# A change to a kernel

A Trainium2 kernel in raw Bass. Each change is traced through the code before it is run; then its result is given, and at the end why.

## The inputs

From the reference program:

~~~python
D_MODEL = 1024
BATCH = 1
SEQ = 512
DEPTH = 1
HGRN_EXPAND = 128
HGRN_WIDTH = D_MODEL
HGRN_HEADS = HGRN_WIDTH // HGRN_EXPAND
HGRN_HEAD_V = HGRN_WIDTH // HGRN_HEADS
HGRN_CHUNK = 16
POOL_WINDOWS = (2, 4, 8, 16)
POOL_GROUPS = len(POOL_WINDOWS)
POOL_WIDTH = D_MODEL
POOL_GROUP_DIM = POOL_WIDTH // POOL_GROUPS
D_FF = 4 * D_MODEL
IN_COLS = 4 * HGRN_WIDTH + POOL_WIDTH + 2 * D_MODEL
DEEPNORM_ALPHA = (2.0 * DEPTH) ** 0.25
DEEPNORM_BETA = (8.0 * DEPTH) ** -0.25
LN_EPS = 1e-5
RMS_EPS = 1e-6
DEPTH_2 = 2
HEAD_DIM = 64
FOX_HEADS = 8
RET_HEADS = 8
FOX_WIDTH = FOX_HEADS * HEAD_DIM
RET_WIDTH = RET_HEADS * HEAD_DIM
EVEN_MIX_WIDTH = FOX_WIDTH + RET_WIDTH
FOX_Q_BLOCK = 128
RET_CHUNK = 128
EVEN_SIZES = (FOX_WIDTH, FOX_WIDTH, FOX_WIDTH, FOX_HEADS, RET_WIDTH, RET_WIDTH, RET_WIDTH, EVEN_MIX_WIDTH)
EVEN_IN = sum(EVEN_SIZES)
EVEN_SPLITS = tuple(int(v) for v in np.cumsum(EVEN_SIZES)[:-1])
NSA_HEADS = 16
NSA_KV_GROUPS = 4
N_BRANCH = 3
CMP_BLOCK = 32
def setup_inputs(seed=0):
    out = dict(first_inputs(seed))
    for name, value in second_inputs(seed + 1).items():
        if name != "x":
            out[name + "_2"] = value
    return out
def setup_inputs(seed=0):
    import zlib
    import numpy as np
    out = dict(_drawn_inputs(seed))
    spreads = {}
    factors = {'lb_logits': 5.079,
     'hgrn_norm_g': 6.294,
     'pool_scale': 3.667,
     'even_b_f_2': 41.875,
     'even_gn_g_2': 2.906,
     'odd_norm_g_2': 3.447,
     'odd_b_gate_2': 7.003,
     'odd_pe_k_2': 8.0,
     'odd_pe_v_2': 3.591}
    for name, (base, spread) in spreads.items():
        noise = np.random.default_rng([zlib.crc32(name.encode()), seed]).standard_normal(out[name].shape)
        drawn = base * np.exp(spread * noise) if base else spread * noise
        out[name] = __import__('jax').numpy.asarray(drawn.astype(out[name].dtype))
    for name, factor in factors.items():
        out[name] = (out[name] * factor).astype(out[name].dtype)
    return out
~~~

## The kernel

This version passes the check below. Parts that the changes do not touch are left out, as marked.

~~~python
from contextlib import ExitStack
import numpy as np
import concourse.bass as bass
from concourse import mybir
F32 = mybir.dt.float32
U32 = mybir.dt.uint32
F16 = mybir.dt.float16
BF16 = mybir.dt.bfloat16
ALU = mybir.AluOpType
ACT = mybir.ActivationFunctionType
AX_X = mybir.AxisListType.X
RMAX = bass.bass_isa.ReduceOp.max
P = 128
SEQ = 512
DM = 1024
TT = SEQ // P
KC = DM // P
SLOTW = 256
# ... lines 19 to 27 left out
HD = 64
NH = 16
NG = 4
NC = 31
# ... lines 32 to 86 left out
    both = np.stack([up, dn])
# ... lines 88 to 96 left out
def build(nc, a, out):
# ... lines 98 to 100 left out
    with ctx:
# ... lines 102 to 108 left out
        slab = [sb(f"slab{i}", [P, 8, SEQ]) for i in range(6)]
        side = sb("side", [P, 18, SEQ])
        res = side[:, 0:8, :].rearrange("p (t h) n -> p t (h n)", t=TT)
        scr = sb("scr", [P, 6, SEQ])
        ident = sb("ident", [P, P])
        ones = sb("ones", [P, P])
        half_mean = sb("half_mean", [P, P])
        tril = sb("tril", [P, P])
# ... lines 117 to 124 left out
        gng = sb("gng", [P, 4])
# ... lines 126 to 137 left out
        bank = ctx.enter_context(nc.psum_tensor("bank", [P, 8, SEQ], F32))
        ps = [bank[:, i, :] for i in range(8)]
        SA, SB = ps[0:4], ps[4:8]
# ... lines 141 to 256 left out
        dve_chain = sem("dve_chain")
        S = {}
# ... lines 259 to 278 left out
        def s_(name):
            if name in counted:
                return counted[name][0]
            if name not in S:
                S[name] = sem(name)
            return S[name]
        def n_(name, n):
            return n + (counted[name][1] if name in counted else 0)
        def counter():
            counts = {}
            def own(s):
                counts[s] = counts.get(s, 0) + 1
                return counts[s]
# ... lines 292 to 321 left out
        ohalves = {"o1": halves(slab[0][:, :, :]), "oe": halves(slab[2][:, :, :]), "oo": halves(slab[1][:, :, :])}
        def out_made(name, n):
            return s_("out_low"), 8 * OUTS.index(name) + n
# ... lines 325 to 331 left out
        vtok = bytok(vslab)
        prob = slab[0]
        normed = bytok(slab[5])
# ... lines 335 to 371 left out
        class Att:
            def __init__(self, name, heads, branches):
                self.name, self.heads, self.branches = name, heads, branches
                self.steps = [(m, b, parts) for m in range(heads // 2) for b in range(branches) for parts in TILES]
            def q(self, h, t):
                r = h % 2 * HD
                return slab[0][r:r + HD, h // 2, t * P:(t + 1) * P]
            def k(self, h, b, n):
                r = h % 2 * HD
                if self.name == "fox":
                    return slab[0][r:r + HD, 4 + h // 2, 0:n]
                return kdup[b][r:r + HD, h // 4, 0:n]
            def v(self, h, b, j):
                c = h * HD if self.name == "fox" else b * 256 + h // 4 * HD
                return vtok[:, j, c:c + HD]
            def bias(self, m, e, n):
                r = slice(e * HD, e * HD + HD)
                if self.name == "fox":
                    return sel[r, m, :], frow_high[r, 0:n]
                return pick[r, m, :], slope_row[r, 0:n]
            def y(self, m):
                return slab[5][:, m, :]
        FOX, NSA = Att("fox", 8, 1), Att("nsa", NH, 2)
        for x, each in (("sc", 1), ("dm", 1), ("ex", 1), ("pn", 2), ("tp0", 1), ("tp1", 1), ("te0", 1), ("te1", 1), ("pv", 1), ("y", 0)):
            both = sem("att_" + x)
            counted["fox_" + x] = both, 0
            counted["nsa_" + x] = both, each * len(FOX.steps) or FOX.heads // 2
        SCORE_SLOTS, PROB_SLOTS, TURNED_SLOTS = 2, 4, 4
        TURN_LAG, VALUE_LAG = 3, 4
        TPB = ps[4:6]
        OB = ps[6:8]
        def scores(i, e):
            return bank[:, 2 * (i % SCORE_SLOTS) + e, :]
        def probs(i, e, w):
            slot = 2 * (i % PROB_SLOTS) + e
            return scr[:, slot, 0:w] if slot < 6 else side[:, (10, 17)[e], 0:w]
# ... lines 408 to 410 left out
            c = 4 * (i % 4) + 2 * part
            return x[:, c:c + 2] if e is None else x[:, c + e:c + e + 1]
        RET_GROUPS = ((0,), (1, 3), (2,))
        RET_AT = {0: 0, 1: 512, 3: 896, 2: 1024}
# ... lines 415 to 420 stand in the diff
        def ret_weights(m, e, j):
            return ret_buffer(m)[:, e, RET_AT[j]:RET_AT[j] + (TT - j) * P]
        gates_flat = gates[:, :, :].rearrange("p t n -> p (t n)")
        def by_rows(x):
# ... lines 425 to 427 left out
        own_place = {
            slot_at("qf", 0): (by_rows(slab[1][:, 2:6, :]), f16_rows(slab[1][:, 6:8, :])),
            slot_at("qf", 1): (by_rows(slab[3][:, 0:4, :]), f16_rows(slab[3][:, 4:6, :])),
# ... lines 431 to 450 left out
        def second_of(key):
            return slot_at("vc", 0) if key == "kc" else slot_at("kf", 0) if key == "qf" else slot_at(key, 1)
# ... lines 453 to 493 left out
        def _(pool):
            def load_gain(name):
                dst, src = gain[name]
                pool.dma_start(dst, src.to_broadcast([P, DM]).rearrange("p (a n) -> p a n", a=2)).then_inc(s_(name + "_gain"), 16)
            for n in range(NSPLIT):
# ... lines 499 to 530 left out
                if n == split_index("vf", 0):
                    pool.wait_ge(s_("qf_mm"), n_("qf_mm", 4))
                    pool.dma_start(slab[3][:, :, :], cd["decay"].rearrange("p (l n) -> p l n", l=8)).then_inc(s_("decay_in"), 16)
# ... lines 534 to 540 left out
                if n == split_index("oe", 2):
                    pool.wait_ge(s_("fox_pv"), len(FOX.steps))
# ... lines 543 to 559 left out
        def _(pe):
# ... lines 561 to 652 left out
            def tok_and_norm(name, src, banks, norm, nsrc, nbanks, lag, key, fbanks, late, nlate=1, between=None):
# ... lines 654 to 673 left out
                def projected(s, w, part):
                    pe.wait_ge(s_(norm + "_ev"), n_(norm + "_ev", part.stop // HD))
# ... lines 676 to 705 left out
            def hgrn_scores(h):
                b = h % 2
                K = [kT[:, h, :]] + [side[:, 9 * b + 1 + i, :] for i in range(4)]
# ... lines 709 to 731 left out
            def hgrn_pv(h):
# ... lines 733 to 736 left out
                for j in range(TT):
                    mm = pe.matmul(SB[0][:, j * P:], vtok[:, j, h * P:(h + 1) * P],
                                   prob[:, 4 * (h % 2) + j, j * P:], start=j == 0, stop=j == TT - 1)
                mm.then_inc(s_("hg_pv"), 1)
            def hgrn_ss(h):
# ... lines 742 to 744 left out
                pe.matmul(SB[1][:, :], ones[:, :], scr[:, 3 + h % 2, :], start=True, stop=True).then_inc(s_("hg_ss"), 1)
            def attention(A):
                n, steps, N = A.name, A.steps, len(A.steps)
                for i in range(N + VALUE_LAG):
                    if i == 0:
                        gate = {"fox": "ze", "nsa": "zo"}[n]
                        pe.wait_ge(s_(gate + "_ev"), n_(gate + "_ev", 6))
                    if i == 1:
                        if n == "fox":
# ... lines 754 to 759 left out
                    if i == VALUE_LAG and n == "nsa":
                        pe.wait_ge(s_("ct_ev"), 16)
                    if i < N:
                        m, b, parts = steps[i]
# ... lines 764 to 767 left out
                            for e in range(2):
                                rows, row = A.bias(m, e, w)
                                pe.matmul(scores(i, e)[:, c:c + w], rows, row, start=c == 0, stop=False)
                        for t, c in parts:
                            w = (t + 1) * P
# ... lines 773 to 778 stand in the diff
                            pe.wait_ge(s_(n + "_pn"), n_(n + "_pn", 2 * s + e + 1))
                            if s >= 1:
                                pe.wait_ge(s_(n + f"_te{e}"), n_(n + f"_te{e}", s))
                            for j in range(width(steps[s][2]) // P):
                                mm = pe.transpose(TPB[e][:, j * P:(j + 1) * P], probs(s, e, SEQ)[:, j * P:(j + 1) * P], ident[:, :])
                            mm.then_inc(s_(n + f"_tp{e}"), 1)
                    if i >= VALUE_LAG:
                        s = i - VALUE_LAG
                        m, b, parts = steps[s]
                        ob = [OB[m % 2][e * HD:e * HD + HD, :] for e in range(2)]
                        first = b == 0 and parts == TILES[0]
                        if first:
                            if m >= 2:
                                pe.wait_ge(s_(n + "_y"), n_(n + "_y", m - 1))
                            if n == "nsa":
                                for e in range(2):
                                    pe.matmul(ob[e], vcmp[m // 4][:, m // 2 * HD:(m // 2 + 1) * HD], pcmp(2 * m + e), start=True, stop=True, skip_group_check=True)
                        for e in range(2):
                            pe.wait_ge(s_(n + f"_te{e}"), n_(n + f"_te{e}", s + 1))
                        for t, c in parts:
                            for j in range(t + 1):
                                for e in range(2):
                                    mm = pe.matmul(ob[e][:, t * P:(t + 1) * P], A.v(2 * m + e, b, j), turned_probs(s, e)[:, c + j * P:c + (j + 1) * P],
# ... lines 802 to 844 stand in the diff
                    pe.wait_ge(s_("blocks"), 2 * x + 2)
                for k in range(KC):
                    c = KC * i + k
                    mm = pe.matmul(hidden_of(x), blocks[x][:, c * NG * NC:(c + 1) * NG * NC], w[:, k, :],
# ... lines 849 to 856 left out
            def second_layer(x):
# ... lines 858 to 860 left out
                if x == 0:
                    for o in range(2):
                        for m in range(2):
                            mm = pe.matmul(SA[2][o * HD:o * HD + HD, 0:NG * NC], w2[0][:, m, :], hid[0][:, m, :],
                                           start=m == 0, stop=m == 1)
                else:
                    for g in range(NG):
                        for m in range(2):
                            mm = pe.matmul(SA[3][0:NC, g * HD:(g + 1) * HD], hid[1][:, m, g * NC:(g + 1) * NC], w2[1][:, m, :],
                                           start=m == 0, stop=m == 1)
                mm.then_inc(s_("cmp_mm"), 1)
            def compressed_scores(g):
# ... lines 873 to 877 left out
                for hg in range(4):
                    h = 4 * g + hg
                    r = h % 2 * HD
                    for t in range(TT):
                        c = (hg // 2 * TT + t) * NC
                        mm = pe.matmul(SA[2 + hg % 2][:, c:c + NC], NSA.q(h, t), kcmp[r:r + HD, g * NC:(g + 1) * NC],
# ... lines 884 to 968 left out
            feat("wa", 8, ghalves, ps, late=(s_("gated"), 8), nlate=2, between=lambda: hgrn_ss(HEADS_H - 1),
                 before={7: lambda: pe.wait_ge(s_("ga_ev"), n_("ga_ev", 8))})
            pe.wait_ge(*out_made("o1", 6))
            tok_and_norm("o1", ohalves["o1"], SA, "ln1", res, SB, 1, "up0", SA, out_made("o1", 8), nlate=2)
            for i, (kind, b) in enumerate(MLP):
# ... lines 974 to 983 left out
            tok_and_norm("dn3", hidden(3)[1], SB, "rms_e", normed, SA, 2, "qf", SB, None)
# ... lines 985 to 995 left out
            tok("vr", 2, xhalves, SB)
            pe.wait_ge(s_("kr_ev"), n_("kr_ev", 4))
            feat("ze", 8, xhalves, SA)
            pe.wait_ge(s_("vr_ev"), n_("vr_ev", 8))
# ... lines 1000 to 1010 stand in the diff
            feat("ks", 2, xhalves, SA)
            first_layer(0, 0)
            pe.wait_ge(s_("vc_ev"), n_("vc_ev", 2))
            pe.wait_ge(s_("vc_half"), 2)
# ... lines 1015 to 1018 left out
            tok("vs", 1, xhalves, VBANKS[0], between=lambda: turn_hidden(0))
# ... lines 1020 to 1039 left out
            pe.wait_ge(*out_made("oo", 7))
            tok_and_norm("oo", ohalves["oo"], SA, None, None, None, 0, None, None, out_made("oo", 8))
            assert sum(taken.values()) == len(stream)
        @block.scalar
        def _(act):
            own = counter()
            def ev(name, n, dst, func=ACT.Copy, bank=None, **kw):
# ... lines 1047 to 1049 left out
            def root(name, kind, t):
# ... lines 1051 to 1125 left out
            for t in (2, 3):
                act.wait_ge(x_in[t], 16)
                act.activation(scr[:, 0:2, :].rearrange("p a n -> p (a n)"), res[:, t, :], ACT.Abs, accum_out=xmax[:, t:t + 1]).then_inc(act_chain, 1)
# ... lines 1129 to 1166 left out
            for m in range(8):
# ... lines 1168 to 1172 left out
                act.activation(scr[:, m % 2, :], SA[m % 4][:, :], ACT.Sigmoid, scale=undo("q", m // 2)).then_inc(s_("q_sg"), 1)
# ... lines 1174 to 1181 left out
            def gate_exps(h):
                act.wait_ge(s_("hg_G"), h + 1)
                act.activation(scr[:, 2, :], scr[:, 1, :], ACT.Exp).then_inc(s_("hg_e"), 1)
                act.activation(scr[:, 0, :], scr[:, 1, :], ACT.Exp, scale=-1.0).then_inc(s_("hg_e"), 1)
# ... lines 1186 to 1200 left out
            def hgrn_gates(h):
# ... lines 1202 to 1204 left out
                if h >= 2:
# ... lines 1206 to 1208 left out
                    act.activation(scr[:, 5, :], SB[1][:, :], ACT.Ln, bias=eps[:, 1:2], scale=1.0 / P).then_inc(s_("hg_ln"), 1)
                if h < HEADS_H:
                    gate_exps(h)
                if h >= 2:
                    act.wait_ge(s_("hg_ln"), h - 1)
                    act.activation(scr[:, 5, :], scr[:, 5, :], ACT.Exp, scale=-0.5).then_inc(s_("hg_rs"), 1)
            def hgrn_copies(h):
# ... lines 1216 to 1221 left out
                act.activation(diag(prob[0:64, p0:p0 + 4, :].rearrange("p j n -> p (j n)"), 64, 64), SA[r % 4][0:64, :].rearrange("p (j n) -> p j n", j=4)[:, :, 64:P],
                               ACT.Copy).then_inc(s_("hg_eva"), 1)
# ... lines 1224 to 1227 left out
                act.activation(prob[:, p0 + 2, 3 * P:4 * P], bank[:, 3 * P:4 * P], ACT.Copy).then_inc(s_("hg_eva"), 1)
                act.wait_ge(s_("hg_eva"), own(s_("hg_eva")))
                act.wait_ge(s_("hg_lvl"), r + 3)
                act.activation(prob[:, p0 + 1, 2 * P:4 * P], SA[(r + 2) % 4][:, 0:2 * P], ACT.Copy).then_inc(s_("hg_eva"), 1)
                act.wait_ge(s_("hg_eva"), own(s_("hg_eva")))
            def hgrn_square(h):
# ... lines 1234 to 1236 left out
                act.activation(scr[:, 3 + h % 2, :], SB[0][:, :], ACT.Square).then_inc(s_("hg_sq"), 1)
                act.wait_ge(s_("hg_sq"), own(s_("hg_sq")))
            first_og = first_slot("og")
            for h in range(HEADS_H + 2):
# ... lines 1241 to 1258 left out
                if h >= 2:
                    act.wait_ge(s_("gate_x"), h - 1)
                    act.activation(ghalves[0][:, h - 2, :], qT[:, h - 2, :], ACT.Copy, scale=xsc[:, 1:2]).then_inc(s_("gate_high"), 1)
            size_of(slot_at("wa", 2))
            high(slot_at("wa", 2))
            def out_high(name, m, x, made, count):
                if m == 0:
                    act.wait_ge(s_("out_scale"), OUTS.index(name) + 1)
                act.wait_ge(s_(made), n_(made, count))
                act.activation(ohalves[name][0][:, m, :], x, ACT.Copy, scale=xsc[:, out_column(name)]).then_inc(s_("out_high"), 1)
# ... lines 1269 to 1288 left out
            for t in range(TT):
                act.activation(res[:, t, :], res[:, t, :], ACT.Copy, scale=ALPHA).then_inc(s_("res_scaled"), 1)
            def hidden_high(b, q):
# ... lines 1292 to 1296 left out
                act.activation(high_half[:, rows, :], x[:, rows, :], ACT.Copy, scale=xsc[:, HIDDEN + b:HIDDEN + b + 1]).then_inc(s_("hid_high"), 1)
# ... lines 1298 to 1343 left out
            for n in range(8):
# ... lines 1345 to 1347 left out
                ev("vf", n, vtok[:, t, s * SLOTW:(s + 1) * SLOTW], bank=SB[n % 4][:, 0:SLOTW], scale=undo("vf", s))
# ... lines 1349 to 1352 left out
            ins = act.activation(frow[0], SA[0][0:8, :], ACT.Identity, bias=bf_[:, 0:1], scale=undo("fl", 0)[0:8, :])
            ins.then_inc(s_("fl_ev"), 1)
# ... lines 1355 to 1369 left out
            for n in range(8):
# ... lines 1371 to 1373 left out
                ev("vr", n, vtok[:, t, 512 + s * SLOTW:512 + (s + 1) * SLOTW], bank=SB[n % 4][:, 0:SLOTW], scale=undo("vr", s))
                if t == 3:
                    following("vr", s)
            for m in range(8):
# ... lines 1378 to 1382 left out
                act.activation(scr[:, m % 2, :], SA[m % 4][:, :], ACT.Sigmoid, scale=undo("ze", m // 2)).then_inc(s_("ze_sg"), 1)
                act.wait_ge(s_("ze_sg"), own(s_("ze_sg")))
                if m % 2 == 0:
                    following("ze", m // 2)
            def attention(A):
# ... lines 1388 to 1395 stand in the diff
                        s = i - TURN_LAG
                        w = width(steps[s][2])
                        if s >= TURNED_SLOTS:
                            act.wait_ge(s_(n + "_pv"), n_(n + "_pv", s - TURNED_SLOTS + 1))
                        for e in range(2):
                            act.wait_ge(s_(n + f"_tp{e}"), n_(n + f"_tp{e}", s + 1))
                            act.activation(turned_probs(s, e)[:, 0:w], TPB[e][:, 0:w], ACT.Copy).then_inc(s_(n + f"_te{e}"), 1)
                    if i < N:
                        parts = steps[i][2]
                        act.wait_ge(s_(n + "_dm"), n_(n + "_dm", i + 1))
                        for e in range(2):
                            if i >= PROB_SLOTS:
                                act.wait_ge(s_(n + f"_tp{e}"), n_(n + f"_tp{e}", i - PROB_SLOTS + 1))
                            for part, (t, c) in enumerate(parts):
                                cc = slice(c, c + (t + 1) * P)
                                ins = act.activation(probs(i, e, SEQ)[:, cc], scores(i, e)[:, cc], ACT.Exp, scale=-1.0,
                                                     bias=pair_stat(tmin, i, part, e), accum_out=pair_stat(tsum, i, part, e))
                        ins.then_inc(s_(n + "_ex"), 1)
                    if i == 1 and n == "nsa":
                        compressed_copy(7)
            act.preload_act_table_set(LN_EXP)
            act.wait_ge(s_("ze_ev"), n_("ze_ev", 8))
# ... lines 1418 to 1437 stand in the diff
                    act.wait_ge(s_("yr"), m - 1)
                root = scr[:, 3 + 2 * (m % 2), :]
                act.activation(root, ps[7][:, :], ACT.Ln, bias=eps[:, 2:3]).then_inc(s_("rt_ln"), 1)
                act.wait_ge(s_("rt_ln"), own(s_("rt_ln")))
                act.activation(root, root, ACT.Exp, scale=-0.5).then_inc(s_("rt_rs"), 1)
# ... lines 1443 to 1456 stand in the diff
            out_slots("oe")
            act.preload_act_table_set(SQRT)
            norms(None, "rms_o", SB, "kc", x="oe_x")
            def block_rows(x, name, m):
                act.wait_ge(s_(name + "_mm"), n_(name + "_mm", m + 1))
                rows = (SA, SB)[x][m][0:HD, :]
                act.activation(a2[x][0:HD, 2 * m, :], rows, ACT.Copy, scale=undo(name, 0)[0:HD, :])
                act.activation(a2[x][HD:P, 2 * m, 0:SEQ - 1], rows[:, 1:SEQ], ACT.Copy, scale=undo(name, 0)[0:HD, :]).then_inc(s_(name + "_ev"), 1)
                act.wait_ge(s_(name + "_ev"), own(s_(name + "_ev")))
            def keys_twice(x, name, m):
                act.wait_ge(s_(name + "_mm"), n_(name + "_mm", m + 1))
                rows = (SA, SB)[x][m][0:HD, :]
                act.activation(kdup[x][0:HD, 2 * m, :], rows, ACT.Copy, scale=undo(name, 0)[0:HD, :])
                act.activation(kdup[x][HD:P, 2 * m, :], rows, ACT.Copy, scale=undo(name, 0)[0:HD, :]).then_inc(s_(name + "_ev"), 1)
# ... lines 1471 to 1476 left out
            def hidden_copy(x):
                act.wait_ge(s_("cmp_t"), x + 1)
                act.activation(hid[x].rearrange("p m n -> p (m n)"), hidden_turned(x), ACT.Copy).then_inc(s_("hid_there"), 1)
# ... lines 1480 to 1484 left out
            def compressed_copy(piece):
                for n in (2 * piece, 2 * piece + 1):
                    act.wait_ge(s_("ct_mm"), n + 1)
                    act.activation(pcmp(n), SB[2 + n % 2][0:NC, :], ACT.Copy).then_inc(s_("ct_ev"), 1)
                    act.wait_ge(s_("ct_ev"), own(s_("ct_ev")))
            period("kc")
            following("kc")
            for m in range(2):
                block_rows(0, "kc", m)
# ... lines 1494 to 1513 left out
            act.activation(kcmp, SA[2][:, 0:NG * NC], ACT.Copy).then_inc(s_("cmp_ev"), 1)
# ... lines 1515 to 1523 left out
            for m in range(8):
# ... lines 1525 to 1537 left out
                if m == 1:
                    period("gl")
                    act.wait_ge(s_("cmp_mm"), 2)
                    for half in vcmp:
                        ins = act.activation(half, SA[3][0:NC, 0:256], ACT.Copy)
                    ins.then_inc(s_("cmp_ev"), 1)
                    act.wait_ge(s_("cmp_ev"), own(s_("cmp_ev")))
                    following("gl")
            for m in range(8):
# ... lines 1547 to 1551 left out
                act.activation(scr[:, m % 2, :], ZBANKS[m % 4][:, :], ACT.Sigmoid, scale=undo("zo", m // 2)).then_inc(s_("zo_sg"), 1)
# ... lines 1553 to 1565 left out
        def _(dve):
# ... lines 1567 to 1583 left out
            def out_low(name, m, x):
                dve.wait_ge(s_("out_high"), 8 * OUTS.index(name) + m + 1)
                dve.scalar_tensor_tensor(ohalves[name][1][:, m, :], x, xsc[:, out_column(name)], ohalves[name][0][:, m, :],
                                         ALU.mult, ALU.subtract).then_inc(s_("out_low"), 1)
# ... lines 1588 to 1606 left out
            def gated_scale(name):
                c, first = out_column(name), split_index(name, 0)
                dve.wait_ge(s_("out_all"), OUTS.index(name) + 1)
                if name == "oe":
                    dve.scalar_tensor_tensor(xexp[:, c], obound[:, 2:3], float(HD) ** 0.5, obound[:, 1:2], ALU.mult, ALU.max).then_inc(dve_chain, 1)
# ... lines 1612 to 1702 left out
            def add(name, n, s, t, banks, alpha):
                dve.wait_ge(s_(name + "_mm"), n_(name + "_mm", n + 1))
                r = res[:, t, s * SLOTW:(s + 1) * SLOTW]
                if name in SPLIT:
                    ins = dve.scalar_tensor_tensor(r, banks[n % 4][:, 0:SLOTW], undo(name, s), r, ALU.mult, ALU.add)
                else:
                    ins = dve.scalar_tensor_tensor(r, r, alpha, banks[n % 4][:, 0:SLOTW], ALU.mult, ALU.add)
                ins.then_inc(s_(name + "_ev"), 1)
# ... lines 1711 to 1893 left out
            def hgrn_levels(h):
                b = h % 2
                K = [kT[:, h, :]] + [side[:, 9 * b + 1 + i, :] for i in range(4)]
# ... lines 1897 to 1913 left out
                dve.tensor_tensor(K[0], K[0], scr[:, 0, :], ALU.mult).then_inc(s_("hg_lv"), 1)
# ... lines 1915 to 1928 left out
                for l in range(1, 4):
# ... lines 1930 to 1935 left out
                    if l < 3:
                        dve.tensor_tensor(by(Q[l + 1], n), by(Q[l], n), wide(mulq[:, l, 0:n], n, w), ALU.mult)
                        ins = dve.tensor_tensor(by(K[l + 1], n), by(K[l], n), wide(mulk[:, l, 0:n], n, w), ALU.mult)
                    else:
                        dve.tensor_tensor(by(Q[4], 4)[:, 2:4, :], by(Q[3], 4)[:, 2:4, :], wide(mulq[:, 3, 2:4], 2, w), ALU.mult)
                        ins = dve.tensor_tensor(by(K[4], 4)[:, 0:2, :], by(K[3], 4)[:, 0:2, :], wide(mulk[:, 3, 0:2], 2, w), ALU.mult)
                    ins.then_inc(s_("hg_lv"), 1)
            def hgrn_cumulate(h):
# ... lines 1944 to 1946 left out
                dve.tensor_tensor_scan(scr[:, 1, :], segment[:, :], scr[:, 0, :], 0.0, ALU.mult, ALU.add).then_inc(dve_chain, 1)
                dve.wait_ge(dve_chain, own(dve_chain))
                G = scr[:, 1, :].rearrange("p (s w) -> p s w", w=CH)
                dve.tensor_copy(segdec[:, 0, :], G[:, :, CH - 1]).then_inc(dve_chain, 1)
                dve.wait_ge(dve_chain, own(dve_chain))
                pairs = G.rearrange("p (i o) w -> p i o w", o=2)[:, :, 0, :]
                ends = segdec[:, 0, :].rearrange("p (i o) -> p i o", o=2)[:, :, 0]
                dve.tensor_tensor(pairs, pairs, ends.unsqueeze(2).to_broadcast([P, 16, CH]), ALU.subtract).then_inc(s_("hg_G"), 1)
# ... lines 1955 to 2016 left out
            for m in range(8):
# ... lines 2018 to 2021 left out
                dve.scalar_tensor_tensor(kT[:, m, :], ps[m][:, :], undo("wa", m // 2), kT[:, m, :], ALU.mult, ALU.mult).then_inc(dve_chain, 1)
# ... lines 2023 to 2039 left out
            for i, (kind, b) in enumerate(MLP):
                split_behind = {1: 0, 2: 1, 4: 2, 6: 3}.get(i)
                if kind == "up":
                    if split_behind is not None:
                        hidden_scale(split_behind)
                    for m in range(8):
# ... lines 2046 to 2052 left out
                        dve.tensor_tensor(hidden(b)[0][:, m, :], scr[:, m % 2, :], scr[:, m % 2, :], ALU.mult).then_inc(s_(f"hid{b}"), 1)
# ... lines 2054 to 2091 left out
            for part, (whole, rest) in enumerate(((frow[1], frow[0]), (frow[0], frow[2]))):
# ... lines 2093 to 2101 left out
            def silu(name, dst, banks, behind=None, last_after=True):
                for m in range(8):
# ... lines 2104 to 2106 left out
                    dve.scalar_tensor_tensor(dst[:, m, :], banks[m % 4][:, :], undo(name, m // 2), scr[:, m % 2, :], ALU.mult,
# ... lines 2108 to 2112 left out
            dve.tensor_reduce(xmax[:, 1:2], vtok[:, :, 0:512], mybir.AxisListType.XY, ALU.max, apply_absolute_value=True)
            dve.tensor_reduce(xmax[:, 2:3], gng[:, :], AX_X, ALU.max, apply_absolute_value=True)
            def bound_behind(name, row):
                dve.wait_ge(s_(name + "_ev"), n_(name + "_ev", row + 1))
                gate_bound(name, slab[5], row)
            def centre(s):
                dve.wait_ge(s_("vr_ev"), n_("vr_ev", TT * (s + 1)))
                v = vtok[:, :, 512 + s * SLOTW:512 + (s + 1) * SLOTW].rearrange("p t (h d) -> p t h d", d=HD)
# ... lines 2121 to 2123 left out
                dve.scalar_tensor_tensor(v, sums.unsqueeze(3).to_broadcast([P, TT, 4, HD]), -1.0 / HD, v, ALU.mult,
# ... lines 2125 to 2127 left out
            with_each[0] = lambda: centre(0)
            with_each[2] = lambda: (bound_behind("ze", 1), centre(1))
            with_each[6] = lambda: (bound_behind("ze", 5), bound_behind("ze", 6), after("ze", 3))
            silu("ze", slab[5], SA, with_each, last_after=False)
            def attention(A):
# ... lines 2133 to 2140 stand in the diff
                        out_low(name, lows[i], A.y(lows[i]))
                    if i < N:
                        dve.wait_ge(s_(n + "_sc"), n_(n + "_sc", i + 1))
                        for t, c in steps[i][2]:
                            last = bank[:, 2 * (i % SCORE_SLOTS):2 * (i % SCORE_SLOTS) + 2, c + t * P:c + (t + 1) * P]
                            ins = dve.tensor_tensor(last, last, future[:, :].unsqueeze(1).to_broadcast([P, 2, P]), ALU.add)
                        ins.then_inc(dve_chain, 1)
                        dve.wait_ge(dve_chain, own(dve_chain))
                        for part, (t, c) in enumerate(steps[i][2]):
                            ins = dve.tensor_reduce(pair_stat(tmin, i, part), bank[:, 2 * (i % SCORE_SLOTS):2 * (i % SCORE_SLOTS) + 2, c:c + (t + 1) * P],
                                                    AX_X, ALU.min)
                        ins.then_inc(s_(n + "_dm"), 1)
                    if 1 <= i < N + 1:
                        s = i - 1
                        dve.wait_ge(s_(n + "_ex"), n_(n + "_ex", s + 1))
                        m, b, parts = steps[s]
                        c = 4 * (s % 4)
                        cols_of = slice(c, c + 2 * len(parts))
                        dve.reciprocal(trec[:, cols_of], tsum[:, cols_of]).then_inc(dve_chain, 1)
                        dve.wait_ge(dve_chain, own(dve_chain))
                        for e in range(2):
                            h = 2 * m + e
                            for part, (t, c) in enumerate(parts):
                                pr = probs(s, e, SEQ)[:, c:c + (t + 1) * P]
                                if n == "fox":
                                    ins = dve.tensor_scalar(pr, pr, pair_stat(trec, s, part, e), None, ALU.mult)
                                else:
                                    ins = dve.tensor_scalar(pr, pr, pair_stat(trec, s, part, e), gates[:, t, 3 * h + 1 + b:3 * h + 2 + b],
                                                            ALU.mult, ALU.mult)
                            ins.then_inc(s_(n + "_pn"), 1)
                    if i == 1:
# ... lines 2172 to 2178 stand in the diff
                dve.wait_ge(s_(n + "_pv"), n_(n + "_pv", len(TILES) * A.branches * (m + 1)))
# ... lines 2180 to 2211 stand in the diff
            def add_positions(x, name):
                for m in range(2):
                    g = slice(2 * m, 2 * m + 2)
                    dve.wait_ge(s_(name + "_ev"), n_(name + "_ev", m + 1))
                    dve.wait_ge(s_(name + "_half"), m + 1)
# ... lines 2217 to 2225 left out
            def second_half(x, name, dst, m, shift):
                dve.wait_ge(s_(name + "_mm"), n_(name + "_mm", m + 1))
                rows = (SA, SB)[x][m][HD:P, :]
                dve.tensor_scalar(dst[0:HD, 2 * m + 1, :], rows, undo(name, 0)[HD:P, :], None, ALU.mult)
                dve.tensor_scalar(dst[HD:P, 2 * m + 1, 0:SEQ - shift], rows[:, shift:SEQ], undo(name, 0)[HD:P, :], None, ALU.mult)                    .then_inc(s_(name + "_half"), 1)
            after("kc")
            for m in range(2):
                second_half(0, "kc", a2[0], m, 1)
            dve.wait_ge(s_("nsa_in"), NSA_IN)
            add_positions(0, "kc")
# ... lines 2236 to 2258 left out
            dve.scalar_tensor_tensor(gates[:, :, :], SA[0].rearrange("p (t n) -> p t n", t=TT)[:, :, 0:48], undo("gl", 0),
                                     bgate[:, :].unsqueeze(1).to_broadcast([P, TT, 48]), ALU.mult, ALU.add).then_inc(s_("gl_ev"), 1)
            dve.wait_ge(s_("gl_ev"), own(s_("gl_ev")))
            after("gl")
            def compressed_start(g):
# ... lines 2264 to 2280 left out
                dve.tensor_tensor(x3, x3, mn.unsqueeze(2).to_broadcast([P, 16, NC]), ALU.subtract).then_inc(s_("cs_d"), 1)
                dve.wait_ge(s_("cs_d"), own(s_("cs_d")))
            def compressed_end(g):
# ... lines 2284 to 2294 left out
                dve.tensor_tensor(x3, x3, rc.unsqueeze(2).to_broadcast([P, 16, NC]), ALU.mult).then_inc(dve_chain, 1)
                dve.wait_ge(dve_chain, own(dve_chain))
                x4 = csc[b].rearrange("p (h n) -> p h n", h=4)
                dve.tensor_tensor(x4, x4, cmask.unsqueeze(1).to_broadcast([P, 4, TT * NC]), ALU.mult).then_inc(s_("cs_p"), 1)
# ... lines 2299 to 2343 left out
~~~

## The check

Each version is built for the chip and then run in the instruction-level simulator with its race detector on. The run must end, and the outputs must be finite and agree with the reference within bounds. A version can fail by a data race, a semaphore race, a deadlock, NaN or inf, wrong values, a read of memory that it has not written, or a refusal by the build. The simulator fills memory that was never written with NaN and refuses most reads of bytes that still belong to an earlier tile. The race detector takes semaphore waits and drains, with what follows from them, as order. Queue order serves between TensorE's matmuls and transposes, except in the row-tile case below; on another engine it does not order a compute instruction's write after an earlier compute instruction's read, whatever the distance. It also counts as data races, when nothing orders them, two engines on one PSUM bank and 32-partition quadrant, reads included; two matmuls from different row tiles of one tiling mode into one bank and quadrant; and two Pool instructions in which different Q7 cores both read or both write the same 16 partitions, the cores being counted from each operand's start partition. A wait on an engine's compute instruction covers its earlier compute instructions. Most reads of SBUF or PSUM bytes last written under another tensor's name are refused, padding included.

## Change 1, to the kernel above

~~~diff
--- before.py
+++ after.py
@@ -415,6 +415,8 @@
         def ret_scores(e, j):
             c = 3 * P if j == 3 else 0
             return bank[:, 2 * RET_GROUPS.index((j,) if j % 2 == 0 else (1, 3)) + e, c:c + (TT - j) * P]
+        def ret_out(m):
+            return ps[4 if m == 3 else 6]
         def ret_buffer(m):
             rows = slab[0][:, 3:8, :] if m % 2 else xT[:, 0:5, :]
             return rows.rearrange("p a n -> p (a n)").rearrange("p (e n) -> p e n", e=2)
@@ -773,6 +775,15 @@
                             for e in range(2):
                                 mm = pe.matmul(scores(i, e)[:, c:c + w], A.q(2 * m + e, t), A.k(2 * m + e, b, w), start=False, stop=t == parts[-1][0])
                         mm.then_inc(s_(n + "_sc"), 1)
+                    if n == "fox" and i == N:
+                        pe.wait_ge(s_("fox_ex"), n_("fox_ex", N - 1))
+                        pair_scores(0, 0)
+                    if n == "fox" and i == N + VALUE_LAG - 1:
+                        pe.wait_ge(s_("fox_ex"), n_("fox_ex", N))
+                        pair_scores(0, 1)
+                        for e in range(2):
+                            pe.wait_ge(s_(f"fox_te{e}"), n_(f"fox_te{e}", N))
+                        pair_scores(0, 2)
                     if TURN_LAG <= i < N + TURN_LAG:
                         s = i - TURN_LAG
                         for e in range(2):
@@ -802,43 +813,48 @@
                                                    start=n == "fox" and first and j == 0, stop=True,
                                                    skip_group_check=True)
                         mm.then_inc(s_(n + "_pv"), 1)
+            def pair_scores(m, group):
+                if m >= 1:
+                    pe.wait_ge(s_("rt_ea"), 3 * (m - 1) + group + 1)
+                for j in RET_GROUPS[group]:
+                    for e in range(2):
+                        r = slice(e * HD, e * HD + HD)
+                        mm = pe.matmul(ret_scores(e, j), slab[1][r, 4 + m, j * P:(j + 1) * P], slab[1][r, m, j * P:],
+                                       start=True, stop=True)
+                mm.then_inc(s_("rt_sc"), 1)
+            def pair_variances(m):
+                pe.wait_ge(s_("rt_sq"), m + 1)
+                if m == 0:
+                    pe.wait_ge(s_("fox_y"), 4)
+                if m >= 1:
+                    pe.wait_ge(s_("rt_ln"), m)
+                pe.matmul(ps[7][:, :], half_mean[:, :], scr[:, 2, :], start=True, stop=True).then_inc(s_("rt_var"), 1)
             def retention():
-                def pair_scores(m):
-                    for group, js in enumerate(RET_GROUPS):
-                        if m >= 1:
-                            pe.wait_ge(s_("rt_ea"), 3 * (m - 1) + group + 1)
-                        for j in js:
-                            for e in range(2):
-                                r = slice(e * HD, e * HD + HD)
-                                mm = pe.matmul(ret_scores(e, j), slab[1][r, 4 + m, j * P:(j + 1) * P], slab[1][r, m, j * P:],
-                                               start=True, stop=True)
-                        mm.then_inc(s_("rt_sc"), 1)
                 def values(m):
-                    pe.wait_ge(s_("rt_ed"), 3 * m + 3)
+                    pe.wait_ge(s_("rt_ea"), 3 * m + 3)
                     if m == 0:
                         pe.wait_ge(s_("vr_centred"), 2)
-                    if m >= 1:
+                        pe.wait_ge(s_("fox_y"), 3)
+                    if 1 <= m < 3:
                         pe.wait_ge(s_("rt_sq"), m)
                         pe.wait_ge(s_("rt_oc"), m)
                     for j in range(TT):
                         for e in range(2):
                             h = 2 * m + e
-                            mm = pe.matmul(ps[6][e * HD:e * HD + HD, j * P:], vtok[:, j, 512 + h * HD:512 + (h + 1) * HD],
+                            mm = pe.matmul(ret_out(m)[e * HD:e * HD + HD, j * P:], vtok[:, j, 512 + h * HD:512 + (h + 1) * HD],
                                            ret_weights(m, e, j), start=j == 0, stop=j == TT - 1)
                     mm.then_inc(s_("rt_pv"), 1)
-                def variances(m):
-                    pe.wait_ge(s_("rt_sq"), m + 1)
-                    if m >= 1:
-                        pe.wait_ge(s_("rt_ln"), m)
-                    pe.matmul(ps[7][:, :], half_mean[:, :], scr[:, 2, :], start=True, stop=True).then_inc(s_("rt_var"), 1)
-                for m in range(5):
+                for m in range(1, 5):
                     if m < 4:
-                        pair_scores(m)
-                    if m >= 2:
-                        variances(m - 2)
-                    if m >= 1:
-                        values(m - 1)
-                variances(3)
+                        for group in range(3):
+                            pair_scores(m, group)
+                    if 2 <= m < 4:
+                        pair_variances(m - 2)
+                    values(m - 1)
+                pair_variances(2)
+            def last_variance():
+                pair_variances(3)
+                pe.wait_ge(s_("rt_oc"), 4)
             def first_layer(x, i):
                 w = slot(("ck", "cv")[x] + str(i))
                 if i == 0:
@@ -1000,11 +1016,11 @@
             pe.wait_ge(s_("frow_both"), 16 * 5)
             pe.wait_ge(s_("decay_in"), 32)
             attention(FOX)
-            pe.wait_ge(s_("fox_y"), 4)
             retention()
             pe.wait_ge(s_("rt_ea"), 12)
             pe.wait_ge(*out_made("oe", 6))
-            tok_and_norm("oe", ohalves["oe"], SA, "rms_o", normed, SB, 1, "kc", SA, out_made("oe", 8), nlate=2)
+            tok_and_norm("oe", ohalves["oe"], SA, "rms_o", normed, SB, 1, "kc", SA, out_made("oe", 8), nlate=2,
+                         between=last_variance)
             feat("vc", 2, xhalves, SB)
             pe.wait_ge(s_("kc_ev"), n_("kc_ev", 2))
             pe.wait_ge(s_("kc_half"), 2)
@@ -1388,8 +1404,8 @@
                 n, steps, N = A.name, A.steps, len(A.steps)
                 per, pairs = len(TILES) * A.branches, A.heads // 2
                 name = {"fox": "oe", "nsa": "oo"}[n]
-                highs = {VALUE_LAG + per * (m + 1) + 1: m for m in range(pairs)}
-                for i in range(max(highs) + 1):
+                highs = {VALUE_LAG + per * (m + 1) + 1: m for m in range(pairs - (n == "fox"))}
+                for i in range(N + VALUE_LAG + 2):
                     if i in highs:
                         out_high(name, highs[i], A.y(highs[i]), n + "_y", highs[i] + 1)
                     if TURN_LAG <= i < N + TURN_LAG:
@@ -1418,20 +1434,16 @@
             attention(FOX)
             def ret_copies(m):
                 for group, js in enumerate(RET_GROUPS):
-                    act.wait_ge(s_("rt_sc"), 3 * m + group + 1)
-                    if m >= 2:
-                        act.wait_ge(s_("rt_pv"), m - 1)
-                    w = sum(TT - j for j in js) * P
-                    act.activation(ret_buffer(m)[:, :, RET_AT[js[0]]:RET_AT[js[0]] + w], bank[:, 2 * group:2 * group + 2, 0:w],
+                    act.wait_ge(s_("rt_ed"), 3 * m + group + 1)
+                    j = js[0]
+                    w = (TT - j) * P
+                    act.activation(ret_buffer(m)[:, :, RET_AT[j] + P:RET_AT[j] + w], bank[:, 2 * group:2 * group + 2, P:w],
                                    ACT.Copy).then_inc(s_("rt_ea"), 1)
             def pair_square(m):
                 act.wait_ge(s_("rt_pv"), m + 1)
                 if m >= 1:
                     act.wait_ge(s_("rt_var"), m)
-                act.activation(scr[:, 2, :], ps[6][:, :], ACT.Square).then_inc(s_("rt_sq"), 1)
-                if m >= 2:
-                    act.wait_ge(s_("yr"), m - 1)
-                act.activation(scr[:, m % 2, :], ps[6][:, :], ACT.Copy).then_inc(s_("rt_oc"), 1)
+                act.activation(scr[:, 2, :], ret_out(m)[:, :], ACT.Square).then_inc(s_("rt_sq"), 1)
             def pair_root(m):
                 act.wait_ge(s_("rt_var"), m + 1)
                 if m >= 2:
@@ -1443,14 +1455,16 @@
             for m in range(5):
                 if m < 4:
                     ret_copies(m)
-                if m == 4:
+                if m == 1:
+                    out_high("oe", 3, FOX.y(3), "fox_y", 4)
+                if 2 <= m < 4:
+                    pair_root(m - 2)
+                if m == 3:
+                    out_high("oe", 4, slab[5][:, 4, :], "yr", 1)
                     out_high("oe", 5, slab[5][:, 5, :], "yr", 2)
-                if m >= 2:
-                    pair_root(m - 2)
                 if m >= 1:
                     pair_square(m - 1)
-                if m == 3:
-                    out_high("oe", 4, slab[5][:, 4, :], "yr", 1)
+            pair_root(2)
             pair_root(3)
             out_high("oe", 6, slab[5][:, 6, :], "yr", 3)
             out_high("oe", 7, slab[5][:, 7, :], "yr", 4)
@@ -2133,8 +2147,9 @@
                 n, steps, N = A.name, A.steps, len(A.steps)
                 per, pairs = len(TILES) * A.branches, A.heads // 2
                 name = {"fox": "oe", "nsa": "oo"}[n]
+                pairs -= n == "fox"
                 lows = {VALUE_LAG + per * (m + 1) + 2: m for m in range(pairs)}
-                for i in range(max(lows) + 1):
+                for i in range(max(max(lows), N) + 1):
                     if i == 6:
                         gated_scale(name)
                     if i in lows:
@@ -2172,7 +2187,7 @@
                         bound_behind({"fox": "ze", "nsa": "zo"}[n], 7)
                     if i == 2 and n == "nsa":
                         after("zo", 3)
-                    if VALUE_LAG + 1 <= i <= N + VALUE_LAG and (i - VALUE_LAG - 1) % per == per - 1:
+                    if VALUE_LAG + 1 <= i <= per * pairs + VALUE_LAG and (i - VALUE_LAG - 1) % per == per - 1:
                         pair_out(A, (i - VALUE_LAG - 1) // per)
             def pair_out(A, m):
                 n = A.name
@@ -2180,32 +2195,45 @@
                 ob = OB[m % 2]
                 dve.tensor_tensor(A.y(m), ob[:, :], slab[5][:, m, :], ALU.mult).then_inc(s_(n + "_y"), 1)
                 dve.wait_ge(s_(n + "_y"), own(s_(n + "_y")))
+            def retention_product(m):
+                dve.wait_ge(s_("rt_sq"), m + 1)
+                if m >= 2:
+                    dve.wait_ge(s_("yr"), m - 1)
+                dve.scalar_tensor_tensor(scr[:, m % 2, :], ret_out(m)[:, :], gng[:, m:m + 1], slab[5][:, 4 + m, :],
+                                         ALU.mult, ALU.mult).then_inc(s_("rt_oc"), 1)
             def retention_out(m):
                 dve.wait_ge(s_("rt_oc"), m + 1)
-                if m >= 1:
-                    dve.wait_ge(s_("yr"), m)
-                dve.scalar_tensor_tensor(scr[:, 4, :], scr[:, m % 2, :], gng[:, m:m + 1], slab[5][:, 4 + m, :], ALU.mult, ALU.mult).then_inc(dve_chain, 1)
-                dve.wait_ge(dve_chain, own(dve_chain))
                 dve.wait_ge(s_("rt_rs"), m + 1)
                 root = scr[:, 3 + 2 * (m % 2), :]
-                dve.tensor_tensor(slab[5][:, 4 + m, :], scr[:, 4, :], root, ALU.mult).then_inc(s_("yr"), 1)
+                dve.tensor_tensor(slab[5][:, 4 + m, :], scr[:, m % 2, :], root, ALU.mult).then_inc(s_("yr"), 1)
             attention(FOX)
             def ret_mask(m):
                 for group, js in enumerate(RET_GROUPS):
-                    dve.wait_ge(s_("rt_ea"), 3 * m + group + 1)
+                    dve.wait_ge(s_("rt_sc"), 3 * m + group + 1)
+                    if m == 0:
+                        dve.wait_ge(s_("fox_pv"), n_("fox_pv", len(FOX.steps) - (2 if group == 0 else 1)))
+                    if m >= 2:
+                        dve.wait_ge(s_("rt_pv"), m - 1)
                     for j in js:
-                        blocks_of = ret_buffer(m)[:, :, RET_AT[j]:RET_AT[j] + P]
-                        ins = dve.tensor_tensor(blocks_of, blocks_of, tril[:, :].unsqueeze(1).to_broadcast([P, 2, P]), ALU.mult)
+                        c = 3 * P if j == 3 else 0
+                        ins = dve.tensor_tensor(ret_buffer(m)[:, :, RET_AT[j]:RET_AT[j] + P], bank[:, 2 * group:2 * group + 2, c:c + P],
+                                                tril[:, :].unsqueeze(1).to_broadcast([P, 2, P]), ALU.mult)
                     ins.then_inc(s_("rt_ed"), 1)
-            for m in range(4):
+            ret_mask(0)
+            pair_out(FOX, 3)
+            ret_mask(1)
+            out_low("oe", 3, FOX.y(3))
+            retention_product(0)
+            for m in (2, 3):
                 ret_mask(m)
-                if m >= 2:
-                    retention_out(m - 2)
+                retention_out(m - 2)
+                retention_product(m - 1)
             out_low("oe", 4, slab[5][:, 4, :])
             out_low("oe", 5, slab[5][:, 5, :])
+            retention_product(3)
             retention_out(2)
+            out_low("oe", 6, slab[5][:, 6, :])
             retention_out(3)
-            out_low("oe", 6, slab[5][:, 6, :])
             out_low("oe", 7, slab[5][:, 7, :])
             norm_bound("rms_o")
             add_and_norm("oe", SA, 1.0, None, "rms_o", normed, SB, "kc")
~~~

### Trace

1. Hunks in order.
- `ret_out(m)`: bank 4 for m=3, else bank 6.
- PE `attention`: `pair_scores(0,0)` at i=N; `pair_scores(0,1)`, `(0,2)` at i=N+3; banks 0–5; waits `fox_ex`, `fox_te0/1`.
- PE `pair_scores`/`pair_variances` lifted out; `values` waits `rt_ea`, `fox_y`; `last_variance` added.
- PE main: `fox_y`≥4 wait removed; `between=last_variance`.
- ACT `attention`: `out_high` for fox pair 3 dropped; range N+6.
- ACT `ret_copies` waits `rt_ed`, copies columns P:w; `pair_square` loses the Copy into `scr[:, m%2]`.
- ACT retention loop reordered.
- DVE `attention`: fox pairs 3, new range and `pair_out` bound.
- DVE `retention_product`, `retention_out`, `ret_mask` reading PSUM, new order.

2. Loop ranges. `TILES` is left out; let T=len(TILES), N=4T. ACT: the old range end 4+per·pairs+2 equals N+6. DVE fox: lows end at 3T+6; `_pn` for the last step needs i=N, which `max(max(lows), N)+1` includes. `pair_out(2)` fires at i=3T+4, inside the range. For nsa the bounds are unchanged.

3. `pair_scores(0,0)` at i=N writes banks 0,1. N is even, so step N-2 last held score slot 0. `fox_ex`≥N-1 covers its Exp, which waited on `_dm`, covering DVE's mask and min there. At i=N+3, group 1 writes banks 2,3 after `fox_ex`≥N. Group 2 writes banks 4,5 (`TPB`) after `fox_te{e}`≥N; the last transpose was issued at i=N+2. The e=0/e=1 row tiles go to different banks. Operands in `slab[1]` are read earlier than before, and their writers are left out; the printed `kr_ev`, `decay_in` and `vr_ev` waits precede `attention(FOX)`.

4. `ret_mask(0)` writes `xT[:, 0:5]`. Do the lagging value matmuls still read there? The `turned_probs` definition is left out. Group 0 waits `fox_pv`≥N-2, leaving steps N-2 and N-1 (turned slots 2,3 as N%4=0) open; groups 1,2 wait N-1, leaving slot 3. Buffer rows are 1280 wide per e: group 0 writes flat 0:512 and 1280:1792 (masks and copies together). Overlap with open slots is undecidable from the printed lines. Progress: `fox_pv` N-2 is issued at PE i=N+1, N-1 at i=N+2, both needing only `_pn` and `_te`, already produced.

5. Banks 0–5 between engines. DVE reads after `rt_sc`; ACT reads after `rt_ed`, incremented by the group's last DVE op; PE rewrites after `rt_ea`≥3(m-1)+group+1. One engine at a time per group. Coverage: group 0 mask 0:128, copy 128:512; group 1 mask 512:640 and 896:1024 (bank 384:512), copy 640:896 from bank 128:384; group 2 mask 1024:1152, copy 1152:1280. Every column of `ret_weights` is written. DVE takes one PSUM input, within the rule on the Trainium skill page PSUM — Partial Sum Buffer.

6. Reuse of `ret_buffer`. m=1 is `slab[0][:, 3:8]`, read by fox score matmuls; `rt_sc`≥4 comes later in PE order and covers them. For m≥2 DVE waits `rt_pv`≥m-1, and ACT inherits that through `rt_ed`. `values(m)` waiting `rt_ea`≥3m+3 covers both writers.

7. Bank 6. `values(0)` waits `fox_y`≥3, the read of `OB[0]` by `pair_out(2)`. ACT's Square follows `rt_pv`; DVE's product follows `rt_sq`; `values(1)`, `values(2)` wait `rt_sq` and `rt_oc`≥m. Bank 4 for `values(3)`: `rt_ea`≥12 covers the last copy of group 2; its order against `pair_scores(3,2)` is TensorE queue order across row tiles, reinforced by the `rt_sc`→`rt_ed`→`rt_ea` chain. Bank 7: `pair_variances(0)` waits `fox_y`≥4, later ones `rt_ln`≥m.

8. `scr` against the fox probabilities, of which slots 0 to 5 live in `scr[:, 0:6]`. Product and Square follow `rt_pv`≥1, a PE instruction later than every fox transpose. `scr[:,2]`: Square m waits `rt_var`≥m. `scr[:, m%2]`: product m≥2 waits `yr`≥m-1, closing the same-engine write-after-read. `root` rewrite waits `yr`≥m-1. `slab[5][:, 4+m]` is read by product m and written by `retention_out(m)` after `rt_oc`≥m+1. `out_low` follows `out_high`, which follows `yr`.

9. `oe` halves lie in `slab[2]`; the write order 0..7 is kept on ACT (3 at m=1; 4,5 at m=3; 6,7 at the end), so `out_high` counts 12..16 still match rows. DVE `out_low` order is 3,4,5,6,7 after 0..2. `own(fox_y)` reaches 4 at `pair_out(FOX, 3)`.

10. Deadlock, queues written out with S scores, V values, Var variances.
PE: S1 V0 S2 Var0 V1 S3 Var1 V2 V3 Var2, then `oe`.
ACT: C0 C1 H3 Sq0 C2 R0 Sq1 C3 R1 H4 H5 Sq2 Sq3 R2 R3 H6 H7.
DVE: M0 Y3 M1 L3 P0 M2 O0 P1 M3 O1 P2 L4 L5 P3 O2 L6 O3 L7.
M0→C0→S1,V0. Y3 needs `fox_pv` N. M1→C1→H3→L3; Sq0→P0. S2→M2→C2. Var0→R0→O0. V1 (rt_oc 1)→Sq1→P1. S3→M3→C3. Var1 (rt_sq 2, rt_ln 1)→R1→O1→H5. V2 (rt_oc 2)→Sq2→P2. V3 needs `rt_ea` 12; Var2 needs `rt_sq` 3, `rt_ln` 2; Sq3 needs `rt_pv` 4 and `rt_var` 3. All met. P3 needs `yr` 2. R2→O2. PE passes `out_made("oe", 6)` after L5.

11. The tail. R3 waits `rt_var`≥4, produced only by `last_variance` through `between`. H6 stands behind R3 on ACT, so rows 6 and 7 of `oe` both need Var3. Is `between` called before the late wait `out_made("oe", 8)`? The body of `tok_and_norm` is left out. The printed signature has `between=None`, so the call is legal, and `nlate=2` matches rows 6,7 being late. The sibling call `feat("wa", ..., late=..., nlate=2, between=lambda: hgrn_ss(...))` has the same shape, where the last gated row depends on that matmul through the Ln and `hg_rs`; this suggests, without proving, the same placement here.

12. Banks during `oe`. The early matmuls write `SA` banks 0–3, freed by `rt_ea`≥12. Var3 writes bank 7 after `rt_ln`≥3. The norm uses `SB` (4–7): bank 4 is covered by `rt_oc`≥4 in `last_variance` (P3 follows Sq3); bank 6 by the same wait, as P2 is earlier on DVE and waited Sq2; bank 7's last Ln precedes `rt_rs`, O3, L7 and the late wait.

13. Removed waits. ACT's `rt_pv` wait in the copies is replaced (step 6). The PE `fox_y`≥4 is split into ≥3 and ≥4 (step 7). The `yr`≥m wait guarded `scr[:,4]`, no longer used here. Numerically, masking before the copy and gating before the root give the same products in fp32. No space is added.

14. Weighing. No printed line shows an unordered access, a miscount or a cycle. Among the points that rest on omitted lines are the position of `between` (a deadlock if late) and the overlap of `turned_probs` with `xT[:, 0:5]` (a race if the waits are short). The riskiest new access is `ret_mask(0)` writing `ret_buffer(0)` during the fox tail, guarded by `dve.wait_ge(s_("fox_pv"), n_("fox_pv", len(FOX.steps) - (2 if group == 0 else 1)))`. The forecast is a pass, with a data race the likeliest alternative.

Verdict before the run: it passes the check (chance of passing: 66 in 100).

### Result

The version passed the check. It also gave the right result on a Trainium2 chip.

## Why change 1 passed

A near version failed with a data race:

~~~text
PsumBankConflict: PSUM bank conflict (core 0): Activation READ(bank) and the earlier DVE READ(bank) both use PSUM bank 0, partitions 0-31, and nothing orders them: the earlier instruction is DVE instruction #1289 and engine Activation is only synchronized with DVE instructions through #1287.
Prior Instruction I-15931 : DVE TensorTensor wait:S[att_pv]>=10 out=[dt.float32@xT_set:[[4096, 128], [1280, 2], [1, 128]]] in=[dt.float32@bank_set:[[4096, 128], [512, 2], [1, 128]], dt.float32@tril_set:[[128, 128], [0, 2], [1, 128]]] op=AluOpType.mult  update:S[rt_ed]++1
[cut]
~~~

From that version to this one:

~~~diff
--- before.py
+++ after.py
@@ -817,5 +817,4 @@
                 if m >= 1:
                     pe.wait_ge(s_("rt_ea"), 3 * (m - 1) + group + 1)
-                    pe.wait_ge(s_("rt_ed"), 3 * (m - 1) + group + 1)
                 for j in RET_GROUPS[group]:
                     for e in range(2):
@@ -834,5 +833,4 @@
                 def values(m):
                     pe.wait_ge(s_("rt_ea"), 3 * m + 3)
-                    pe.wait_ge(s_("rt_ed"), 3 * m + 3)
                     if m == 0:
                         pe.wait_ge(s_("vr_centred"), 2)
@@ -1021,5 +1019,4 @@
             retention()
             pe.wait_ge(s_("rt_ea"), 12)
-            pe.wait_ge(s_("rt_ed"), 12)
             pe.wait_ge(*out_made("oe", 6))
             tok_and_norm("oe", ohalves["oe"], SA, "rms_o", normed, SB, 1, "kc", SA, out_made("oe", 8), nlate=2,
@@ -1438,9 +1435,5 @@
             def ret_copies(m):
                 for group, js in enumerate(RET_GROUPS):
-                    act.wait_ge(s_("rt_sc"), 3 * m + group + 1)
-                    if m == 0:
-                        act.wait_ge(s_("fox_pv"), n_("fox_pv", len(FOX.steps) - (2 if group == 0 else 1)))
-                    if m >= 2:
-                        act.wait_ge(s_("rt_pv"), m - 1)
+                    act.wait_ge(s_("rt_ed"), 3 * m + group + 1)
                     j = js[0]
                     w = (TT - j) * P
@@ -2204,5 +2197,5 @@
                 dve.wait_ge(s_(n + "_y"), own(s_(n + "_y")))
             def retention_product(m):
-                dve.wait_ge(s_("rt_pv"), m + 1)
+                dve.wait_ge(s_("rt_sq"), m + 1)
                 if m >= 2:
                     dve.wait_ge(s_("yr"), m - 1)
~~~

The most fragile place is the retention score banks 0–5, now read by two engines: `ret_mask` on VectorE takes the diagonal blocks, and `ret_copies` on ScalarE takes columns `P:w` of the same banks. The rule comes from the check and from the Trainium skill, PSUM — Partial Sum Buffer: two engines on one bank and quadrant collide, read against read and at disjoint columns too. Message and page agree.

The line that keeps it right is `act.wait_ge(s_("rt_ed"), 3 * m + group + 1)`; `rt_ed` is raised by the group's last mask. The chain is `rt_sc`, `rt_ed`, `rt_ea`, so ScalarE also inherits VectorE's `fox_pv` and `rt_pv` waits.

In the near version `ret_copies` waited on `rt_sc`, `fox_pv` and `rt_pv`, none raised by VectorE, so both engines were released by the same counts. I-15931 is the first mask: it writes `xT` with step 1280, reads `bank` and `tril`, waits `att_pv>=10` and raises `rt_ed`. The Activation read of bank 0 is likely the group 0 copy; the message is cut before it.

`retention_product` waiting on `rt_sq` in place of `rt_pv` closes the same kind of conflict with the Square on banks 6 and 4; that conflict appearing is not run.

The trace in hindsight. Step 5 decided it with the `rt_sc`, `rt_ed`, `rt_ea` chain.

Step 4, "needing only `_pn` and `_te`", is false: `att_pv>=10` gives N=12, T=3, so count 10 is step 9, first of pair 3, which also waits `fox_y`≥2; `pair_out` of pair 1 at i=10 meets it.

Step 7, "TensorE queue order across row tiles", is false: in bank 4 the stationary operands of both start at partition 0, one row tile, so queue order serves between these matmuls; `rt_ea`≥12 orders bank 4 too.

Steps 3, 4 and 11 rested on left-out lines, and 11 on an analogy with `feat("wa", ...)`. The pass settles that `between` runs before the late wait and that the `fox_pv` waits left no reported race on `xT`.

To carry over. When a change makes ScalarE and VectorE both read one PSUM bank and quadrant, even at disjoint columns, check that one waits, directly or through other engines, on the other's last read there or on a later compute instruction of that engine; both waiting on the matmul's semaphore does not order them.
